# A change to a kernel

A Trainium2 kernel in Tile for eight cores. Each change is traced through the code before it is run; then its result is given, and at the end why.

## The inputs

From the reference program:

~~~python
D_MODEL = 1024
BATCH = 1
SEQ = 256
DEPTH = 2
HEAD_DIM = 64
HY_WIDTH = D_MODEL // 2
HY_ORDER = 2
HY_FILT_HIDDEN = 64
HY_POS_BANDS = 16
HY_EMB = 1 + 2 * HY_POS_BANDS
HY_FAST_DECAY_PCT = 0.3
HY_SLOW_DECAY_PCT = 1.5
HY_DECAY_TARGET = 1e-2
WINDOWS = (128, 512, 2048)
DILATIONS = (1, 4, 16)
N_GROUPS = 3
HEADS_PER_GROUP = 4
N_ATT_HEADS = N_GROUPS * HEADS_PER_GROUP
ATT_WIDTH = N_ATT_HEADS * HEAD_DIM
ATT_OUT = HEADS_PER_GROUP * HEAD_DIM
REL_BUCKETS = 32
REL_MAX_DISTANCE = 1024
D_FF = (8 * D_MODEL // 3) // 128 * 128
N_BRANCH = 2
IN_WIDTH = 3 * HY_WIDTH + 3 * ATT_WIDTH
EPS = 1e-6
NEG = -1e30
kernel_name = "hybrid_hyena_dilated_attn_macaron"
_first_inputs = setup_float32
_narrow_inputs = setup_float32
~~~

The reference program's inputs, by name, type and shape, before any split over the cores:

~~~text
x: bfloat16 [1, 256, 1024]
rel_bias: bfloat16 [32, 12]
ffn1_norm: bfloat16 [2, 1024]
ffn1_w_gate: bfloat16 [2, 1024, 2688]
ffn1_w_up: bfloat16 [2, 1024, 2688]
ffn1_w_down: bfloat16 [2, 2688, 1024]
mix_norm: bfloat16 [2, 1024]
w_in: bfloat16 [2, 1024, 3840]
w_gate: bfloat16 [2, 1024, 2048]
b_gate: bfloat16 [2, 2048]
hy_conv_w: bfloat16 [2, 3, 1536]
hy_conv_b: bfloat16 [2, 1536]
hy_filt_w1: bfloat16 [2, 33, 64]
hy_filt_b1: bfloat16 [2, 64]
hy_filt_w2: bfloat16 [2, 64, 64]
hy_filt_b2: bfloat16 [2, 64]
hy_filt_w3: bfloat16 [2, 64, 2048]
hy_skip: bfloat16 [2, 2, 512]
q_norm: bfloat16 [2, 64]
k_norm: bfloat16 [2, 64]
w_hy_proj: bfloat16 [2, 512, 1024]
w_at_proj: bfloat16 [2, 256, 1024]
w_out: bfloat16 [2, 1024, 1024]
ffn2_norm: bfloat16 [2, 1024]
ffn2_w_gate: bfloat16 [2, 1024, 2688]
ffn2_w_up: bfloat16 [2, 1024, 2688]
ffn2_w_down: bfloat16 [2, 2688, 1024]
~~~

## The kernel

This version passes the check below. Parts that the changes do not touch are left out, as marked.

~~~python
import math
import numpy as np
import concourse.bass as bass
from concourse import mybir
A3 = ("core_a", "core_b", "hbm")
BF = mybir.dt.bfloat16
F16 = mybir.dt.float16
F32 = mybir.dt.float32
AF = mybir.ActivationFunctionType
OP = mybir.AluOpType
AX = mybir.AxisListType
EPS = 1e-6
NEG = -1e30
ASC = 2.0 ** -6
GSC = 2.0 ** -5
def input_shard_spec():
    return {
        "ffn1_w_gate": (None, None, A3), "ffn1_w_up": (None, None, A3), "ffn1_w_down": (None, A3, None),
        "ffn2_w_gate": (None, None, A3), "ffn2_w_up": (None, None, A3), "ffn2_w_down": (None, A3, None),
        "w_hy_proj": (None, None, A3), "w_at_proj": (None, None, A3), "w_out": (None, None, A3),
    }
def _perm():
    return np.concatenate([np.arange(0, 256, 2), np.arange(1, 256, 2)])
def _bucket(rel):
    rel = np.asarray(rel)
    n = np.abs(rel)
    nf = np.maximum(n, 1).astype(np.float32)
    large = 8 + (np.log(nf / np.float32(8)) / np.float32(math.log(128.0)) * np.float32(8)).astype(np.int32)
    large = np.minimum(large, 15)
    return np.where(rel > 0, 16, 0) + np.where(n < 8, n, large)
def _constants():
# ... lines 32 to 45 left out
    fwd = fw.reshape(2, 128, 4, 128).transpose(1, 0, 2, 3)
# ... lines 47 to 57 left out
    eye = np.eye(128, dtype=np.float32)
# ... lines 59 to 67 left out
    return dict(msk=msk.astype(np.float16), zT=zT, dec=np.ascontiguousarray(dec2.astype(np.float16)),
                fwd=np.ascontiguousarray(fwd.astype(np.float16)), inv=np.ascontiguousarray(inv.astype(np.float16)),
                oh=np.ascontiguousarray(oh.reshape(33, 1280)).astype(np.float16),
                eye=np.ascontiguousarray(np.stack([eye, up, dn], 1)).astype(np.float16))
def kernel(tc, ins, outs):
    nc = tc.nc
    out = outs[0]
    pid = nc.partition_id()
    par = pid % 2
    omp = (pid + 1) % 2
    hd = pid // 2
    cst = {k: nc.inline_tensor(v, name="cst_" + k) for k, v in _constants().items()}
    V, S, G, T, SY = nc.vector, nc.scalar, nc.gpsimd, nc.tensor, nc.sync
    with tc.sbuf_pool(name="pers", bufs=1) as P, tc.sbuf_pool(name="work", bufs=2) as W, \
            tc.psum_pool(name="ps", bufs=8) as PSP, tc.tile_pool(name="dr", bufs=1, space=bass.MemoryType.DRAM) as DR:
        su_cm = tc.sbuf_pool(name="setup", bufs=1)
        SU = su_cm.__enter__()
        def ps(shape, dt=F32):
            return PSP.tile(shape, dt, name="ps", tag="ps")
        loads = []
        def load(out, in_, lag=3):
            ins_ = SY.dma_start(out=out, in_=in_)
            if len(loads) >= lag and len(loads) > 12:
                tc.add_manual_dep(ins_.ins, loads[-lag].name,
                                  mybir.DependencyInfo(mybir.DependencyClass.Sync, mybir.DependencyReason.DATA), reason="pace")
            loads.append(ins_.ins)
        S.preload_act_table_set("silu_and_others")
        nhalf = P.tile([128, 1], F32, name="nhalf")
        V.memset(nhalf[:], -0.5)
        def RSQ(o, i):
            G.tensor_tensor(o, i, nhalf[:].to_broadcast(list(i.shape)), OP.pow)
        xt = SU.tile([128, 2, 1024], BF, name="xt")
        xo = SU.tile([128, 2, 128], BF, name="xo")
        xsrc = ins["x"][0].rearrange("(i b) f -> i b f", b=2)
        for b in range(2):
            SY.dma_start(out=xt[:, b], in_=xsrc[:, b])
        eyes = P.tile([128, 3, 128], F16, name="eyes")
        SY.dma_start(out=eyes[:], in_=cst["eye"][:])
        eye, sup, sdn = eyes[:, 0, :], eyes[:, 1, :], eyes[:, 2, :]
        rows = SU.tile([64, 128], BF, name="rows")
        V.memset(rows[:], 0.0)
# ... lines 109 to 115 left out
        FW = {}
        for l in range(2):
            for n in ("ffn1", "ffn2"):
# ... lines 119 to 121 left out
                FW[n, l] = (P.tile([128, 8, 2, 336], BF, name=f"{n}gu{l}"), P.tile([128, 2, 1024], BF, name=f"{n}da{l}"),
                            P.tile([80, 1024], BF, name=f"{n}db{l}"))
        def load_gu(n, l, split):
            gu = FW[n, l][0]
            for j, w in enumerate(("gate", "up")):
                src = ins[f"{n}_w_{w}"][l].rearrange("(k p) f -> p k f", p=128)
                st = 8 // split
                for q in range(split):
                    load(gu[:, q * st:(q + 1) * st, j, :], src[:, q * st:(q + 1) * st])
        def load_d(n, l, split):
            gu, da, db = FW[n, l]
            d = ins[f"{n}_w_down"][l]
            if split == 1:
                load(da[:], d[0:256, :].rearrange("(j p) f -> p j f", p=128))
            else:
                for j in range(2):
                    load(da[:, j], d[j * 128:(j + 1) * 128, :])
            load(db[:], d[256:336, :])
        wi = [P.tile([128, 8, 768], BF, name=f"wi{l}") for l in range(2)]
        wgt = [P.tile([128, 8, 256], BF, name=f"wgt{l}") for l in range(2)]
        why = [P.tile([64, 8, 128], BF, name=f"why{l}") for l in range(2)]
        wat = [P.tile([64, 4, 128], BF, name=f"wat{l}") for l in range(2)]
        wo = [P.tile([128, 8, 128], BF, name=f"wo{l}") for l in range(2)]
        def load_wi(l, idx):
            src = ins["w_in"][l].rearrange("(k p) f -> p k f", p=128)
            cols = []
            for t in (0, 1, 2):
                cols.append((t * 512, pid * 64))
            for (t, g) in ((1, 0), (2, 0), (0, 0), (0, 1), (0, 2), (1, 1), (1, 2), (2, 1), (2, 2)):
                cols.append((1536 + t * 768 + g * 256, hd * 64))
            for i in idx:
                base, dyn = cols[i]
                load(wi[l][:, :, i * 64:(i + 1) * 64], src[:, :, base:base + 512 if i < 3 else base + 256][:, :, bass.ds(dyn, 64)])
        def load_wg(l):
            gsrc = ins["w_gate"][l].rearrange("(k p) f -> p k f", p=128)
            for t in range(2):
                for q in range(2):
                    load(wgt[l][:, q * 4:q * 4 + 4, t * 128:(t + 1) * 128],
                         gsrc[:, q * 4:q * 4 + 4, t * 1024:(t + 1) * 1024][:, :, bass.ds(pid * 128, 128)])
        def load_wp(l):
            load(wat[l][:], ins["w_at_proj"][l].rearrange("(c p) f -> p c f", p=64))
            load(why[l][:], ins["w_hy_proj"][l].rearrange("(c p) f -> p c f", p=64))
            src = ins["w_out"][l].rearrange("(k p) f -> p k f", p=128)
            for q in range(2):
                load(wo[l][:, q * 4:q * 4 + 4], src[:, q * 4:q * 4 + 4])
# ... lines 167 to 175 left out
        msk = SU.tile([64, 6], F16, name="msk")
        SY.dma_start(out=msk[:], in_=cst["msk"][:, :, bass.ds(pid, 1)].rearrange("p j o -> p (j o)"))
        load(FW["ffn1", 0][0][:, :, 1, :], ins["ffn1_w_up"][0].rearrange("(k p) f -> p k f", p=128))
        zT = SU.tile([33, 256], F32, name="zT")
        load(zT[:], cst["zT"][:])
        w1b = SU.tile([33, 2, 64], BF, name="w1b")
        load(w1b[:], ins["hy_filt_w1"].rearrange("l k h -> k l h"), 6)
        w2b = SU.tile([128, 64], BF, name="w2b")
        load(w2b[:], ins["hy_filt_w2"].rearrange("l k h -> (l k) h"), 6)
        fb = SU.tile([128, 2], BF, name="fb")
# ... lines 186 to 188 left out
        oh = SU.tile([33, 1280], F16, name="oh")
        load(oh[:], cst["oh"][:], 6)
        tab = SU.tile([33, 3], BF, name="tab")
        V.memset(tab[32:33, :], NEG)
        load(tab[0:32, :], ins["rel_bias"].rearrange("r (g h) -> r g h", h=4)[:, :, bass.ds(hd, 1)], 6)
        w3b = SU.tile([128, 4, 64], BF, name="w3b")
        load(w3b[:], ins["hy_filt_w3"].rearrange("l k (q c) -> (l k) q c", q=4)[:, :, bass.ds(pid * 64, 64)], 6)
        dec = SU.tile([128, 4, 64], F16, name="dec")
        load(dec[:], cst["dec"].rearrange("p b d c -> p (b d) c")[:, :, bass.ds(pid * 64, 64)], 6)
        crow = SU.tile([1, 22, 64], BF, name="crow")
        cbrow = P.tile([1, 6, 64], BF, name="cbrow")
        load(crow[:, 0:18, :], ins["hy_conv_w"].rearrange("l a (t c) -> (l a t) c", t=3).unsqueeze(0)[:, :, bass.ds(pid * 64, 64)], 6)
        load(crow[:, 18:22, :], ins["hy_skip"].rearrange("l o c -> (l o) c").unsqueeze(0)[:, :, bass.ds(pid * 64, 64)], 6)
        load(cbrow[:], ins["hy_conv_b"].rearrange("l (t c) -> (l t) c", t=3).unsqueeze(0)[:, :, bass.ds(pid * 64, 64)], 6)
        load_wi(0, (3, 4, 0, 1, 2, 5, 6, 7, 8, 9, 10, 11))
        fwd = P.tile([128, 2, 4, 128], F16, name="fwd")
        load(fwd[:], cst["fwd"][:])
        inv = P.tile([128, 4, 256], F16, name="inv")
        load(inv[:], cst["inv"][:])
        load_wg(0)
        load_wp(0)
# ... lines 210 to 213 left out
        load_wi(1, (3, 4, 0, 1, 2, 5, 6, 7, 8, 9, 10, 11))
        load_wg(1)
        load_wp(1)
        ones = P.tile([128, 128], BF, name="ones")
        V.memset(ones[:], 1.0)
        onesd = P.tile([128, 1], BF, name="onesd")
        V.memset(onesd[:], 1.0 / 1024)
        eyeb = P.tile([128, 128], BF, name="eyeb")
        V.tensor_copy(eyeb[:], eye)
        pw = ps([128, 512])
        for n in range(11):
            T.matmul(pw[:], eyeb[:], xt[:, 0, 0:512], start=True, stop=True)
        hT = SU.tile([128, 2, 8, 128], F16, name="hT")
        h0s = []
        yg = P.tile([128, 2, 8, 128], F16, name="yg")
        for b in range(2):
            ss = SU.tile([128, 1], F32, name="ss0", bufs=2)
            S.activation(yg[:, b].bitcast(BF).rearrange("p r f -> p (r f)"), xt[:, b, :], AF.Square, accum_out=ss[:])
            V.tensor_scalar(ss[:], ss[:], 1.0 / 1024, EPS, OP.mult, OP.add)
            RSQ(ss[:], ss[:])
            h0 = SU.tile([128, 1024], F16, name="h0", bufs=2)
            V.tensor_scalar_mul(h0[:], xt[:, b, :], ss[:])
            h0s.append(h0)
        pcol = ps([128, 64], BF)
        T.transpose(pcol[:], rows[:], eyeb[0:64, 0:64])
        colv = P.tile([128, 64], F32, name="colv")
        V.tensor_copy(colv[:], pcol[:])
        g0 = colv[:, rowix["ffn1_norm", 0]:rowix["ffn1_norm", 0] + 8]
        for b in range(2):
            pt = ps([128, 8, 128], F16)
            for k in range(8):
                T.transpose(pt[:, k, :], h0s[b][:, k * 128:(k + 1) * 128], eye)
            V.tensor_tensor(hT[:, b, 0:6], pt[:, 0:6], g0[:, 0:6].unsqueeze(2).to_broadcast([128, 6, 128]), OP.mult)
            for k in (6, 7):
                S.activation(hT[:, b, k], pt[:, k], AF.Copy, scale=g0[:, k:k + 1])
        RS = 0.5 / ASC
        NS = 42
        xg = {i: P.tile([128, 2, 8, 128], F16, name=f"xg{i}") for i in range(1, 4)}
        xg[4], xg[5] = xg[1], xg[2]
        ssg = {i: P.tile([128, 2, 8], F32, name=f"ssg{i}") for i in range(1, 6)}
        a2 = {}
        for i in range(4):
            a2[i] = P.tile([128, 2, 8, 128], F16, name=f"a2{i}") if i < 2 else a2[i - 2]
        hyr = P.tile([64, 8, 256], F16, name="hyr")
        atr = P.tile([64, 8, 128], F16, name="atr")
        og = xg[3][:].bitcast(BF)
        shared = [t[:] for t in [xg[1], xg[2], xg[3]] + list(ssg.values()) + [a2[0], a2[1], hyr, atr, yg]]
        cc_cm = tc.collective(replica_groups=[list(range(8))], shared_outs=shared, sems=NS)
        cc = cc_cm.__enter__()
        nsem = [0]
        def bcast(dst, src, acq, **kw):
            s = cc.sems[nsem[0]]
            nsem[0] += 1
            inc = cc.remote_dma_broadcast_einops(dst, src, remote_sem=s, **kw)
            cc.wait_inc(s, inc, acquire=[acq])
        bgh = P.tile([128, 4], F32, name="bgh")
        gqk = P.tile([128, 2, 2], F32, name="gqk")
        gcur = P.tile([128, 5, 3], F32, name="gcur")
        xres = P.tile([128, 256], F32, name="xres")
        xrg = P.tile([128, 256], F32, name="xrg")
        def setup_cols():
            i0 = rowix["bg", 0]
            V.tensor_scalar_mul(bgh[:], colv[:, i0:i0 + 4], 0.5)
            for t, n in enumerate(("q_norm", "k_norm")):
                V.tensor_scalar_mul(gqk[:, :, t], colv[:, rowix[n]:rowix[n] + 2], 0.125 if t == 0 else 1.0)
            pown = ps([128, 6])
            sel = SU.tile([64, 128], BF, name="sel")
            V.tensor_copy(sel[:], rows[:])
            T.matmul(pown[:], sel[:], msk[:], start=True, stop=True)
            for q, sc in enumerate((GSC, GSC * RS, GSC * 0.5)):
                V.tensor_scalar_mul(gcur[:, :, q], pown[:, 0:5], sc)
            for b in range(2):
# ... lines 286 to 289 left out
        def send_x(i, b, pr, scale, q, wm=0):
            bs = slice(b * 128, (b + 1) * 128)
            x16 = W.tile([128, 128], F16, name="x16")
            V.scalar_tensor_tensor(x16[:], pr[:], gcur[:, i - 1, q:q + 1], xrg[:, bs], OP.mult, OP.add)
            bcast(xg[i][:, b], x16[:], xg[i][:, b], repeat="R p f -> S p R f")
            if wm:
                warm(x16[:], wm)
            V.scalar_tensor_tensor(xres[:, bs], pr[:], scale, xres[:, bs], OP.mult, OP.add)
            sq = W.tile([128, 128], BF, name="sq")
            S.activation(sq[:], xres[:, bs], AF.Square)
            pm = ps([128, 1])
            T.matmul(pm[:], sq[:], onesd[:], start=True, stop=True)
            sc = W.tile([128, 1], F32, name="sc")
            V.tensor_copy(sc[:], pm[:])
            bcast(ssg[i][:, b], sc[:], ssg[i][:, b], repeat="R p f -> S p (R f)")
            if i < 5:
                S.activation(xrg[:, bs], xres[:, bs], AF.Copy, scale=gcur[:, i, 0:1])
        def reduce_x(fi, b, i):
            pr = ps([128, 128])
            for R in range(8):
                T.matmul(pr[:], eye, a2[fi][:, b, R, :], start=(R == 0), stop=(R == 7))
            send_x(i, b, pr, RS, 1)
        def bcast_row(col, dst, mul):
            dgn = W.tile([128, 128], F16, name="dgn")
            V.tensor_scalar(dgn[:], eye, col, mul, OP.mult, OP.mult)
            pb = ps([128, 128])
            T.matmul(pb[:], ones[:], dgn[:], start=True, stop=True)
            V.tensor_copy(dst, pb[:])
        def norm_col(i, b):
            ms = W.tile([128, 1], F32, name="ms")
            V.reduce_sum(ms[:], ssg[i][:, b], AX.X)
            V.tensor_scalar(ms[:], ms[:], EPS, None, OP.add)
            RSQ(ms[:], ms[:])
            return ms
        BL = ((0, 128), (128, 128), (256, 80))
        class FF:
            def __init__(self, n, l, b, fi, rhs, norm=None):
                self.w = FW[n, l]
                self.b, self.fi, self.rhs, self.norm = b, fi, rhs, norm
                self.pg = {}
                self.rb = None
                self.act = W.tile([128, 3, 128], F16, name="act")
            def gu(self, j, qs=(0, 1)):
                o, m = BL[j]
                if j not in self.pg:
                    self.pg[j] = ps([128, 2, 128])
                pg = self.pg[j]
                for q in qs:
                    for k in range(8):
                        T.matmul(pg[0:m, q, :], self.w[0][:, k, q, o:o + m], self.rhs[:, k, :], start=(k == 0), stop=(k == 7))
            def col(self):
                self.ms = norm_col(*self.norm)
            def bc(self):
                self.rb = W.tile([128, 128], F32, name="rb")
                bcast_row(self.ms[:], self.rb[:], 1.0 / GSC)
            def acts(self, j):
                o, m = BL[j]
                pg, rb, act = self.pg[j], self.rb, self.act
                s = W.tile([128, 128], F16, name="s")
                if rb is None:
                    S.activation(s[0:m], pg[0:m, 0, :], AF.Silu)
                    V.scalar_tensor_tensor(act[0:m, j, :], pg[0:m, 1, :], ASC, s[0:m], OP.mult, OP.mult)
                else:
                    gr = W.tile([128, 128], F16, name="gr")
                    ur = W.tile([128, 128], F16, name="ur")
                    V.tensor_tensor(gr[0:m], pg[0:m, 0, :], rb[0:m], OP.mult)
                    S.activation(s[0:m], gr[0:m], AF.Silu)
                    V.scalar_tensor_tensor(ur[0:m], pg[0:m, 1, :], ASC, rb[0:m], OP.mult, OP.mult)
                    V.tensor_tensor(act[0:m, j, :], s[0:m], ur[0:m], OP.mult)
            def down(self):
                _, da, db = self.w
                act = self.act
                part = W.tile([128, 8, 128], F16, name="part")
                for hf in range(2):
                    pd = ps([128, 4, 128])
                    for o in range(4):
                        c = (hf * 4 + o) * 128
                        for j in range(2):
                            T.matmul(pd[:, o, :], da[:, j, c:c + 128], act[:, j, :], start=(j == 0), stop=False)
                        T.matmul(pd[:, o, :], db[:, c:c + 128], act[0:80, 2, :], start=False, stop=True)
                    if hf == 0:
                        S.activation(part[:, 0:4, :], pd[:], AF.Copy)
                    else:
                        V.tensor_copy(part[:, 4:8, :], pd[:])
                bcast(a2[self.fi][:, self.b], part[:], a2[self.fi][:, self.b], rearrange="R p S f -> S p R f")
        def table(name):
            tc.keep_in_program_order(S.preload_act_table_set(name))
        def warm(stat, n):
            pw = ps([128, 512])
            for _ in range(n):
                T.matmul(pw[0:stat.shape[1], :], stat, fwd[0:stat.shape[0], 0].rearrange("p a f -> p (a f)"), start=True, stop=True)
        cvw = [P.tile([128, 3, 192], F16, name=f"cw{l}") for l in range(2)]
        gt = P.tile([128, 2, 4, 256], F16, name="gt")
        bt = P.tile([128, 512], BF, name="bt")
        def filters():
            w1f = SU.tile([33, 2, 64], F32, name="w1f")
            V.tensor_copy(w1f[:], w1b[:])
            w2f = SU.tile([128, 64], F32, name="w2f")
            V.tensor_copy(w2f[:], w2b[:])
            fbf = SU.tile([128, 2], F32, name="fbf")
            V.tensor_copy(fbf[:], fb[:])
            MAG = 12582912.0
            def sin_of(pm, bias, dst):
                a = SU.tile([128, 256], F32, name="sa")
                nn = SU.tile([128, 256], F32, name="sn")
                V.tensor_scalar(a[:], pm[:], bias, None, OP.add)
                V.tensor_scalar(nn[:], a[:], 1.0 / (2 * math.pi), MAG, OP.mult, OP.add)
                V.tensor_scalar(nn[:], nn[:], MAG, -2 * math.pi, OP.subtract, OP.mult)
                V.tensor_tensor(a[:], a[:], nn[:], OP.add)
                V.tensor_scalar(a[:], a[:], 3.14159, -3.14159, OP.min, OP.max)
                S.activation(dst, a[:], AF.Sin)
# ... lines 401 to 403 left out
            h1 = SU.tile([128, 256], F32, name="h1")
# ... lines 405 to 410 left out
            h2 = SU.tile([128, 256], F16, name="h2")
            sin_of(pm2, fbf[:, 1:2], h2[:])
            yield
            kd = SU.tile([128, 2, 2, 2, 2, 64], F16, name="kd")
# ... lines 415 to 421 left out
            sqk = SU.tile([128, 2, 2, 2, 2, 64], BF, name="sqk")
# ... lines 423 to 425 left out
            for hf in range(2):
                n = 0
                for tb in range(2):
                    for d in range(2):
                        T.matmul(pss[:, hf:hf + 1], sqk[:, tb, d, hf].rearrange("p o c -> p (o c)"), ones[:, 0:1], start=(n == 0), stop=(n == 3))
                        n += 1
            rsc = SU.tile([128, 2], F32, name="rsc")
            V.tensor_scalar(rsc[:], pss[:], EPS, None, OP.add)
            RSQ(rsc[:], rsc[:])
            pmn = SU.tile([128, 2, 2, 256], F16, name="pmn")
            kf = kd[:].rearrange("p t d l o c -> p t d (l o c)")
            V.tensor_tensor(pmn[:, 0], kf[:, :, 0, :], kf[:, :, 1, :], OP.add)
            V.tensor_tensor(pmn[:, 1], kf[:, :, 0, :], kf[:, :, 1, :], OP.subtract)
            rs = SU.tile([128, 256], F32, name="rs")
            for hf in range(2):
                bcast_row(rsc[:, hf:hf + 1], rs[:, hf * 128:(hf + 1) * 128], 1.0 / 256)
            skb = SU.tile([128, 256], F32, name="skb")
            for n0, n1 in ((0, 512), (512, 1024), (1024, 1408)):
                pb = ps([128, 512])
                T.matmul(pb[:, 0:n1 - n0], ones[0:1, :], crow[:].rearrange("p a c -> p (a c)")[:, n0:n1], start=True, stop=True)
                for l in range(2):
                    a, e = max(n0, l * 576), min(n1, l * 576 + 576)
                    if a < e:
                        S.activation(cvw[l][:].rearrange("p a c -> p (a c)")[:, a - l * 576:e - l * 576], pb[:, a - n0:e - n0], AF.Copy)
                if n1 == 1408:
                    V.tensor_scalar_mul(skb[:], pb[:, 1152 - n0:1408 - n0], 1.0 / 256)
            yield
            for fbk in range(4):
                pf = ps([128, 256])
                ri = fbk // 2
                for tb in range(2):
                    T.matmul(pf[:], fwd[:, tb, fbk, :], pmn[:, ri, tb, :], start=(tb == 0), stop=(tb == 1))
                if ri == 0:
                    V.tensor_tensor(gt[:, 0, fbk, :], pf[:], rs[:], OP.mult)
                    V.tensor_tensor(gt[:, 0, fbk, :], gt[:, 0, fbk, :], skb[:], OP.add)
                    S.activation(gt[:, 0, fbk + 2, :], gt[:, 0, fbk, :], AF.Copy)
                else:
                    V.tensor_tensor(gt[:, 1, fbk - 2, :], pf[:], rs[:], OP.mult)
                    S.activation(gt[:, 1, fbk, :], gt[:, 1, fbk - 2, :], AF.Copy, scale=-1.0)
            yield
        def bias_table():
            trep = SU.tile([128, 1280], BF, name="trep")
            for n, (n0, n1, g) in enumerate(((0, 512, 0), (512, 768, 0), (768, 1024, 1), (1024, 1280, 2))):
                pb = ps([128, 512])
                T.matmul(pb[:, 0:n1 - n0], tab[:, g:g + 1].to_broadcast([33, 128]), oh[:, n0:n1], start=True, stop=True)
                if n % 2:
                    V.tensor_copy(trep[:, n0:n1], pb[:, 0:n1 - n0])
                else:
                    S.activation(trep[:, n0:n1], pb[:, 0:n1 - n0], AF.Copy)
            scr = DR.tile([128 * 1280], BF, name="scr")
            S.dma_start(out=scr[:].rearrange("(p f) -> p f", p=128), in_=trep[:])
            return scr
        def bias_load(scr):
            fl = scr[0:128 * 1279].rearrange("(i w) -> i w", w=1279)
            S.dma_start(out=bt[:, 0:256].rearrange("p (a w) -> p a w", a=2),
                        in_=fl[:, bass.ds(omp * 256 + 127, 512)].rearrange("p (a w) -> p a w", a=2)[:, :, 0:128])
            for c in (3, 4):
                S.dma_start(out=bt[:, (c - 1) * 128:c * 128], in_=fl[:, c * 256 + 127:c * 256 + 255])
        def mixer(l, i, MX, early):
            X = xg[i]
            wiw, wgw = wi[l], wgt[l]
            pkv = ps([128, 2, 128])
            phy = ps([128, 2, 192])
            def kvhy(b):
                for k in range(8):
                    T.matmul(pkv[:, b, :], X[:, b, k, :], wiw[:, k, 192:320], start=(k == 0), stop=(k == 7))
                for k in range(8):
                    T.matmul(phy[:, b, :], X[:, b, k, :], wiw[:, k, 0:192], start=(k == 0), stop=(k == 7))
            kvhy(0)
            early()
            xp = MX.tile([128, 8, 128], F16, name="xp", bufs=1)
            V.tensor_copy(xp[:], X[:, bass.ds(par, 1)].rearrange("p o k t -> p (o k) t"))
            kvhy(1)
            pow_ = ps([128, 448])
            for k in range(8):
                T.matmul(pow_[:], xp[:, k, :], wiw[:, k, 320:768], start=(k == 0), stop=(k == 7))
            mst = MX.tile([128, 2], F32, name="mst", bufs=1)
            V.reduce_sum(mst[:], ssg[i][:], AX.X)
            V.tensor_scalar(mst[:], mst[:], EPS, GSC * GSC, OP.add, OP.mult)
            rt = MX.tile([128, 2], F32, name="rt", bufs=1)
            S.activation(rt[:], mst[:], AF.Ln)
            S.activation(rt[:], rt[:], AF.Exp, scale=-0.5)
            mo = MX.tile([128, 2], F32, name="mo", bufs=1)
            V.tensor_copy(mo[:, 0:1], mst[:, bass.ds(par, 1)])
            V.tensor_copy(mo[:, 1:2], rt[:, bass.ds(par, 1)])
            eo = MX.tile([128, 3], F32, name="eo", bufs=1)
            V.tensor_scalar_mul(eo[:, 0:1], mo[:, 0:1], EPS)
            V.tensor_scalar_mul(eo[:, 1:3], mst[:], EPS)
            hp = MX.tile([128, 2, 192], F16, name="hp", bufs=1)
            for b in range(2):
                S.activation(hp[:, b, :], phy[:, b, :], AF.Copy, scale=rt[:, b:b + 1])
            qsq = MX.tile([128, 7, 64], F32, name="qsq", bufs=1)
            S.activation(qsq[:, 5:7, :], pkv[:, :, 0:64], AF.Square)
            S.activation(qsq[:, 0:5, :], pow_[:, 0:320].rearrange("p (h d) -> p h d", d=64), AF.Square)
            hw = MX.tile([128, 3, 2, 192], F16, name="hw", bufs=1)
            for tap in range(3):
                V.tensor_tensor(hw[:, tap], hp[:], cvw[l][:, tap:tap + 1, :].to_broadcast([128, 2, 192]), OP.mult)
            ssq = MX.tile([128, 7], F32, name="ssq", bufs=1)
            V.reduce_sum(ssq[:], qsq[:], AX.X)
            rq = MX.tile([128, 7], F32, name="rq", bufs=1)
            V.tensor_scalar(rq[:, 0:5], ssq[:, 0:5], 1.0 / 64, eo[:, 0:1], OP.mult, OP.add)
            V.scalar_tensor_tensor(rq[:, 5:7], ssq[:, 5:7], 1.0 / 64, eo[:, 1:3], OP.mult, OP.add)
            S.activation(rq[:], rq[:], AF.Ln)
            S.activation(rq[:], rq[:], AF.Exp, scale=-0.5)
            pgt = {}
            def gates(t):
                pg = ps([128, 2, 128])
                for b in range(2):
                    for k in range(8):
                        T.matmul(pg[:, b, :], wgw[:, k, t * 128:(t + 1) * 128], X[:, b, k, :], start=(k == 0), stop=(k == 7))
                pgt[t] = pg
            gates(1)
            pc = ps([128, 2, 192])
            for b in range(2):
                mats = [(eye, hw[:, 1, b]), (eye, hw[:, 2, 1] if b == 0 else hw[:, 0, 0]), (sup, hw[:, 0, 1]) if b == 0 else (sdn, hw[:, 2, 0])]
                T.matmul(pc[:, b, :], ones[0:1, :], cbrow[:, l * 3:l * 3 + 3].rearrange("p a c -> p (a c)"), start=True, stop=False)
                for n, (m, rr) in enumerate(mats):
                    T.matmul(pc[:, b, :], m, rr, start=False, stop=(n == 2))
            qk = MX.tile([128, 7, 64], F16, name="qk", bufs=1)
            V.tensor_tensor(qk[:, 5:7, :], pkv[:, :, 0:64], rq[:, 5:7].unsqueeze(2).to_broadcast([128, 2, 64]), OP.mult)
            V.tensor_tensor(qk[:, 0:5, :], pow_[:, 0:320].rearrange("p (h d) -> p h d", d=64), rq[:, 0:5].unsqueeze(2).to_broadcast([128, 5, 64]), OP.mult)
            pt = ps([64, 7, 128], F16)
            for j in (5, 6, 0, 1, 2, 3, 4):
                T.transpose(pt[:, j, :], qk[:, j, :], eye)
            hc = MX.tile([128, 2, 192], F16, name="hc", bufs=1)
            S.activation(hc[:], pc[:], AF.Copy)
            qt = MX.tile([64, 7, 128], F16, name="qt", bufs=1)
            V.tensor_scalar_mul(qt[:, 0:3, :], pt[:, 0:3, :], gqk[0:64, l, 0:1])
            S.activation(qt[:, 3:7, :], pt[:, 3:7, :], AF.Copy, scale=gqk[0:64, l, 1:2])
            psc = ps([128, 512])
            T.matmul(psc[:], eyeb[:], bt[:], start=True, stop=False, skip_group_check=True)
            z = hc[:, :, 0:64]
            def dft(z):
                pu = ps([128, 4, 64])
                for fbk in range(4):
                    for b in range(2):
                        T.matmul(pu[:, fbk, :], fwd[:, b, fbk, :], z[:, b, :], start=(b == 0), stop=(b == 1))
                return pu
            def mulf(pu, o):
                tt = MX.tile([128, 2, 4, 64], F16, name="tt", bufs=2)
                c0 = (l * 2 + o) * 64
                for n in range(2):
                    V.tensor_tensor(tt[:, n], pu[:], gt[:, n, :, c0:c0 + 64], OP.mult)
                return tt
            def idft(tt):
                pv = ps([128, 2, 64])
                for b in range(2):
                    bs = slice(b * 128, (b + 1) * 128)
                    n = 0
                    for tn in range(2):
                        for fbk in range(4):
                            fi = fbk if tn == 0 else (fbk + 2) % 4
                            T.matmul(pv[:, b, :], inv[:, fi, bs], tt[:, tn, fbk, :], start=(n == 0), stop=(n == 7))
                            n += 1
                return pv
            def gate(pv, o):
                zn = MX.tile([128, 2, 64], F16, name="zn", bufs=2)
                V.tensor_tensor(zn[:], pv[:], hc[:, :, 64 * (o + 1):64 * (o + 2)], OP.mult)
                return zn[:]
            pu = dft(z)
            T.matmul(psc[:, 0:256], qt[:, 0, :], qt[:, 5:7, :].rearrange("p a t -> p (a t)"), start=False, stop=False, skip_group_check=True)
            T.matmul(psc[:, 256:384], qt[:, 1, :], qt[:, 3, :], start=False, stop=False, skip_group_check=True)
            T.matmul(psc[:, 384:512], qt[:, 2, :], qt[:, 4, :], start=False, stop=True, skip_group_check=True)
            gates(0)
            vv = MX.tile([128, 4, 64], F16, name="vv", bufs=1)
            S.activation(vv[:, 2:4, :], pow_[:, 320:448].rearrange("p (h d) -> p h d", d=64), AF.Copy, scale=mo[:, 1:2])
            nm = MX.tile([128, 1], F32, name="nm", bufs=1)
            V.tensor_reduce(nm[:], psc[:], AX.X, OP.max, negate=True)
            pr = MX.tile([128, 512], F16, name="pr", bufs=1)
            den = MX.tile([128, 1], F32, name="den", bufs=1)
            S.activation(pr[:], psc[:], AF.Exp, bias=nm[:], accum_out=den[:])
            tt = mulf(pu, 0)
            V.reciprocal(den[:], den[:])
            dg = MX.tile([128, 128], F16, name="dg", bufs=1)
            V.tensor_scalar_mul(dg[:], eye, den[:])
            table("silu_and_others")
            for b in range(2):
                S.activation(vv[:, b, :], pkv[:, b, 64:128], AF.Copy, scale=rt[:, b:b + 1])
            rbm = MX.tile([128, 256], F32, name="rbm", bufs=1)
            for b in range(2):
                dgn = W.tile([128, 128], F16, name="dgn")
                V.tensor_scalar_mul(dgn[:], eye, rt[:, b:b + 1])
                pb = ps([128, 128])
                T.matmul(pb[:], ones[:], dgn[:], start=True, stop=True)
                V.tensor_copy(rbm[:, b * 128:(b + 1) * 128], pb[:])
            pv = idft(tt)
            ppt = ps([128, 4, 128])
            for j in range(4):
                T.matmul(ppt[:, j, :], pr[:, j * 128:(j + 1) * 128], dg[:], start=True, stop=True)
            z = gate(pv, 0)
            prt = MX.tile([128, 4, 128], F16, name="prt", bufs=1)
            S.activation(prt[:], ppt[:], AF.Copy)
            pu = dft(z)
            tt = mulf(pu, 1)
# ... lines 620 to 622 left out
            ya = MX.tile([64, 128], F16, name="ya", bufs=1)
            S.activation(ya[:], pya[:], AF.Copy)
            bcast(atr[:], ya[:], atr[:], repeat="R p f -> S p R f")
            pv = idft(tt)
            z = gate(pv, 1)
# ... lines 628 to 630 left out
            zt = MX.tile([64, 256], F16, name="zt", bufs=1)
# ... lines 632 to 634 left out
            tg = MX.tile([128, 2, 256], F32, name="tg", bufs=1)
# ... lines 636 to 641 left out
            yb = MX.tile([128, 256], F32, name="yb", bufs=1)
            V.scalar_tensor_tensor(yb[:], tg[:, 1, :], 1.0, pat[:], OP.add, OP.mult)
            y16 = MX.tile([128, 256], F16, name="y16", bufs=1)
            for b in range(2):
# ... lines 646 to 649 left out
                ya2 = MX.tile([128, 128], F32, name="ya2", bufs=2)
# ... lines 651 to 654 left out
            for b in range(2):
                px = ps([128, 128])
                for k in range(8):
                    T.matmul(px[:], wo[l][:, k, :], yg[:, b, k, :], start=(k == 0), stop=(k == 7))
                send_x(i + 1, b, px, 0.5, 2, 7 if b else 0)
        setup_cols()
        flt = filters()
        F = [FF("ffn1", 0, b, 0, hT[:, b]) for b in range(2)]
        for b in range(2):
            for j in range(3):
                F[b].gu(j, (0,))
        next(flt)
        for j in range(3):
            F[0].gu(j, (1,))
            F[0].acts(j)
        next(flt)
        for j in range(3):
            F[1].gu(j, (1,))
            F[1].acts(j)
        F[0].down()
        F[1].down()
        scr = bias_table()
        reduce_x(0, 0, 1)
        next(flt)
        mx_cm = tc.sbuf_pool(name="mixp", bufs=1)
        MX = mx_cm.__enter__()
        table("natural_log_exp_and_others")
        def early0():
            reduce_x(0, 1, 1)
            bias_load(scr)
            next(flt)
            next(flt)
        mixer(0, 1, MX, early0)
        load_gu("ffn2", 1, 2)
        load_d("ffn2", 1, 2)
        F = [FF("ffn2", 0, b, 1, xg[2][:, b], (2, b)) for b in range(2)]
        H = [FF("ffn1", 1, b, 2, xg[3][:, b], (3, b)) for b in range(2)]
        def first(f):
            f.gu(0)
            f.col()
            f.gu(1)
            f.bc()
            f.acts(0)
            f.acts(1)
            f.gu(2)
            f.acts(2)
# ... lines 701 to 729 left out
        H[1].acts(2)
        reduce_x(2, 0, 4)
        H[1].down()
        table("natural_log_exp_and_others")
        mixer(1, 4, MX, lambda: reduce_x(2, 1, 4))
        F = [FF("ffn2", 1, b, 3, xg[5][:, b], (5, b)) for b in range(2)]
        first(F[0])
        F[1].gu(0)
# ... lines 738 to 745 left out
        eyr = P.tile([128, 128], F16, name="eyr")
        V.tensor_scalar_mul(eyr[:], eye, 1.0 / RS)
        osrc = out[0].rearrange("(i b) f -> i b f", b=2)
        def final(b):
            xl = W.tile([128, 128], F16, name="xl")
            V.tensor_copy(xl[:], xres[:, b * 128:(b + 1) * 128])
            po = ps([128, 128])
            T.matmul(po[:], xl[:], eyr[:], start=True, stop=False)
            for R in range(8):
                T.matmul(po[:], a2[3][:, b, R, :], eye, start=False, stop=(R == 7))
            ob = W.tile([128, 128], BF, name="ob")
            S.activation(ob[:], po[:], AF.Copy, scale=RS)
            bcast(og[:, b], ob[:], og[:, b], repeat="R p f -> S p R f")
# ... lines 759 to 767 left out
~~~

## The check

Each version is built for the chip and then run in the instruction-level simulator with its race detector on. The run must end, and the outputs must be finite and agree with the reference within bounds. A version can fail by a data race, a semaphore race, a deadlock, NaN or inf, wrong values, a read of memory that it has not written, or a refusal by the build. The simulator fills memory that was never written with NaN and refuses most reads of bytes that still belong to an earlier tile. Tile gives a tile its slot at its first write; tiles of one tag take their slots in the order in which the code first writes them, while other ready work may be reordered; a deadlock over slots is found when the kernel is built. The race detector takes semaphore waits and drains, with what follows from them, as order. Queue order serves between TensorE's matmuls and transposes, except in the row-tile case below; on another engine it does not order a compute instruction's write after an earlier compute instruction's read, whatever the distance. It also counts as data races, when nothing orders them, two engines on one PSUM bank and 32-partition quadrant, reads included; two matmuls from different row tiles of one tiling mode into one bank and quadrant; and two Pool instructions in which different Q7 cores both read or both write the same 16 partitions, the cores being counted from each operand's start partition. A wait on an engine's compute instruction covers its earlier compute instructions. Most reads of SBUF or PSUM bytes last written under another tensor's name are refused, padding included.

## Change 1, to the kernel above

~~~diff
--- before.py
+++ after.py
@@ -85,15 +85,22 @@
         def ps(shape, dt=F32):
             return PSP.tile(shape, dt, name="ps", tag="ps")
         loads = []
-        def load(out, in_, lag=3):
+        def load(out, in_, lag=4):
             ins_ = SY.dma_start(out=out, in_=in_)
             if len(loads) >= lag and len(loads) > 12:
                 tc.add_manual_dep(ins_.ins, loads[-lag].name,
                                   mybir.DependencyInfo(mybir.DependencyClass.Sync, mybir.DependencyReason.DATA), reason="pace")
             loads.append(ins_.ins)
+        def pin(i):
+            return tc.keep_in_program_order(i)
         S.preload_act_table_set("silu_and_others")
         nhalf = P.tile([128, 1], F32, name="nhalf")
-        V.memset(nhalf[:], -0.5)
+        pin(V.memset(nhalf[:], -0.5))
+        ones = P.tile([128, 512], BF, name="ones")
+        V.memset(ones[:], 1.0)
+        pw = ps([128, 512])
+        for n in range(11):
+            T.matmul(pw[:], ones[:, 0:128], ones[:], start=True, stop=True)
         def RSQ(o, i):
             G.tensor_tensor(o, i, nhalf[:].to_broadcast(list(i.shape)), OP.pow)
         xt = SU.tile([128, 2, 1024], BF, name="xt")
@@ -214,21 +221,37 @@
         load_wi(1, (3, 4, 0, 1, 2, 5, 6, 7, 8, 9, 10, 11))
         load_wg(1)
         load_wp(1)
-        ones = P.tile([128, 128], BF, name="ones")
-        V.memset(ones[:], 1.0)
         onesd = P.tile([128, 1], BF, name="onesd")
         V.memset(onesd[:], 1.0 / 1024)
         eyeb = P.tile([128, 128], BF, name="eyeb")
         V.tensor_copy(eyeb[:], eye)
-        pw = ps([128, 512])
-        for n in range(11):
-            T.matmul(pw[:], eyeb[:], xt[:, 0, 0:512], start=True, stop=True)
+        RS = 0.5 / ASC
+        NS = 42
+        xg = {i: P.tile([128, 2, 8, 128], F16, name=f"xg{i}") for i in range(1, 4)}
+        xg[4], xg[5] = xg[1], xg[2]
+        ssg = {i: P.tile([128, 2, 8], F32, name=f"ssg{i}") for i in range(1, 6)}
+        a2 = {}
+        for i in range(4):
+            a2[i] = P.tile([128, 2, 8, 128], F16, name=f"a2{i}") if i < 2 else a2[i - 2]
+        hyr = P.tile([64, 8, 256], F16, name="hyr")
+        atr = P.tile([64, 8, 128], F16, name="atr")
+        yg = P.tile([128, 2, 8, 128], F16, name="yg")
+        og = xg[3][:].bitcast(BF)
+        shared = [t[:] for t in [xg[1], xg[2], xg[3]] + list(ssg.values()) + [a2[0], a2[1], hyr, atr, yg]]
+        cc_cm = tc.collective(replica_groups=[list(range(8))], shared_outs=shared, sems=NS)
+        cc = cc_cm.__enter__()
+        nsem = [0]
+        def bcast(dst, src, acq, **kw):
+            s = cc.sems[nsem[0]]
+            nsem[0] += 1
+            inc = cc.remote_dma_broadcast_einops(dst, src, remote_sem=s, **kw)
+            cc.wait_inc(s, inc, acquire=[acq])
+        gt = P.tile([128, 2, 4, 256], F16, name="gt")
         hT = SU.tile([128, 2, 8, 128], F16, name="hT")
         h0s = []
-        yg = P.tile([128, 2, 8, 128], F16, name="yg")
         for b in range(2):
             ss = SU.tile([128, 1], F32, name="ss0", bufs=2)
-            S.activation(yg[:, b].bitcast(BF).rearrange("p r f -> p (r f)"), xt[:, b, :], AF.Square, accum_out=ss[:])
+            S.activation(gt[:, b].bitcast(BF).rearrange("p r f -> p (r f)"), xt[:, b, :], AF.Square, accum_out=ss[:])
             V.tensor_scalar(ss[:], ss[:], 1.0 / 1024, EPS, OP.mult, OP.add)
             RSQ(ss[:], ss[:])
             h0 = SU.tile([128, 1024], F16, name="h0", bufs=2)
@@ -246,26 +269,6 @@
             V.tensor_tensor(hT[:, b, 0:6], pt[:, 0:6], g0[:, 0:6].unsqueeze(2).to_broadcast([128, 6, 128]), OP.mult)
             for k in (6, 7):
                 S.activation(hT[:, b, k], pt[:, k], AF.Copy, scale=g0[:, k:k + 1])
-        RS = 0.5 / ASC
-        NS = 42
-        xg = {i: P.tile([128, 2, 8, 128], F16, name=f"xg{i}") for i in range(1, 4)}
-        xg[4], xg[5] = xg[1], xg[2]
-        ssg = {i: P.tile([128, 2, 8], F32, name=f"ssg{i}") for i in range(1, 6)}
-        a2 = {}
-        for i in range(4):
-            a2[i] = P.tile([128, 2, 8, 128], F16, name=f"a2{i}") if i < 2 else a2[i - 2]
-        hyr = P.tile([64, 8, 256], F16, name="hyr")
-        atr = P.tile([64, 8, 128], F16, name="atr")
-        og = xg[3][:].bitcast(BF)
-        shared = [t[:] for t in [xg[1], xg[2], xg[3]] + list(ssg.values()) + [a2[0], a2[1], hyr, atr, yg]]
-        cc_cm = tc.collective(replica_groups=[list(range(8))], shared_outs=shared, sems=NS)
-        cc = cc_cm.__enter__()
-        nsem = [0]
-        def bcast(dst, src, acq, **kw):
-            s = cc.sems[nsem[0]]
-            nsem[0] += 1
-            inc = cc.remote_dma_broadcast_einops(dst, src, remote_sem=s, **kw)
-            cc.wait_inc(s, inc, acquire=[acq])
         bgh = P.tile([128, 4], F32, name="bgh")
         gqk = P.tile([128, 2, 2], F32, name="gqk")
         gcur = P.tile([128, 5, 3], F32, name="gcur")
@@ -304,16 +307,16 @@
             bcast(ssg[i][:, b], sc[:], ssg[i][:, b], repeat="R p f -> S p (R f)")
             if i < 5:
                 S.activation(xrg[:, bs], xres[:, bs], AF.Copy, scale=gcur[:, i, 0:1])
-        def reduce_x(fi, b, i):
+        def reduce_x(fi, b, i, wm=0):
             pr = ps([128, 128])
             for R in range(8):
                 T.matmul(pr[:], eye, a2[fi][:, b, R, :], start=(R == 0), stop=(R == 7))
-            send_x(i, b, pr, RS, 1)
+            send_x(i, b, pr, RS, 1, wm)
         def bcast_row(col, dst, mul):
             dgn = W.tile([128, 128], F16, name="dgn")
             V.tensor_scalar(dgn[:], eye, col, mul, OP.mult, OP.mult)
             pb = ps([128, 128])
-            T.matmul(pb[:], ones[:], dgn[:], start=True, stop=True)
+            T.matmul(pb[:], ones[:, 0:128], dgn[:], start=True, stop=True)
             V.tensor_copy(dst, pb[:])
         def norm_col(i, b):
             ms = W.tile([128, 1], F32, name="ms")
@@ -377,9 +380,8 @@
         def warm(stat, n):
             pw = ps([128, 512])
             for _ in range(n):
-                T.matmul(pw[0:stat.shape[1], :], stat, fwd[0:stat.shape[0], 0].rearrange("p a f -> p (a f)"), start=True, stop=True)
+                T.matmul(pw[0:stat.shape[1], :], stat, ones[0:stat.shape[0], :], start=True, stop=True)
         cvw = [P.tile([128, 3, 192], F16, name=f"cw{l}") for l in range(2)]
-        gt = P.tile([128, 2, 4, 256], F16, name="gt")
         bt = P.tile([128, 512], BF, name="bt")
         def filters():
             w1f = SU.tile([33, 2, 64], F32, name="w1f")
@@ -442,7 +444,7 @@
             skb = SU.tile([128, 256], F32, name="skb")
             for n0, n1 in ((0, 512), (512, 1024), (1024, 1408)):
                 pb = ps([128, 512])
-                T.matmul(pb[:, 0:n1 - n0], ones[0:1, :], crow[:].rearrange("p a c -> p (a c)")[:, n0:n1], start=True, stop=True)
+                T.matmul(pb[:, 0:n1 - n0], ones[0:1, 0:128], crow[:].rearrange("p a c -> p (a c)")[:, n0:n1], start=True, stop=True)
                 for l in range(2):
                     a, e = max(n0, l * 576), min(n1, l * 576 + 576)
                     if a < e:
@@ -477,10 +479,10 @@
             return scr
         def bias_load(scr):
             fl = scr[0:128 * 1279].rearrange("(i w) -> i w", w=1279)
-            S.dma_start(out=bt[:, 0:256].rearrange("p (a w) -> p a w", a=2),
-                        in_=fl[:, bass.ds(omp * 256 + 127, 512)].rearrange("p (a w) -> p a w", a=2)[:, :, 0:128])
+            pin(S.dma_start(out=bt[:, 0:256].rearrange("p (a w) -> p a w", a=2),
+                        in_=fl[:, bass.ds(omp * 256 + 127, 512)].rearrange("p (a w) -> p a w", a=2)[:, :, 0:128]))
             for c in (3, 4):
-                S.dma_start(out=bt[:, (c - 1) * 128:c * 128], in_=fl[:, c * 256 + 127:c * 256 + 255])
+                pin(S.dma_start(out=bt[:, (c - 1) * 128:c * 128], in_=fl[:, c * 256 + 127:c * 256 + 255]))
         def mixer(l, i, MX, early):
             X = xg[i]
             wiw, wgw = wi[l], wgt[l]
@@ -496,9 +498,6 @@
             xp = MX.tile([128, 8, 128], F16, name="xp", bufs=1)
             V.tensor_copy(xp[:], X[:, bass.ds(par, 1)].rearrange("p o k t -> p (o k) t"))
             kvhy(1)
-            pow_ = ps([128, 448])
-            for k in range(8):
-                T.matmul(pow_[:], xp[:, k, :], wiw[:, k, 320:768], start=(k == 0), stop=(k == 7))
             mst = MX.tile([128, 2], F32, name="mst", bufs=1)
             V.reduce_sum(mst[:], ssg[i][:], AX.X)
             V.tensor_scalar(mst[:], mst[:], EPS, GSC * GSC, OP.add, OP.mult)
@@ -511,22 +510,29 @@
             eo = MX.tile([128, 3], F32, name="eo", bufs=1)
             V.tensor_scalar_mul(eo[:, 0:1], mo[:, 0:1], EPS)
             V.tensor_scalar_mul(eo[:, 1:3], mst[:], EPS)
+            qsq = MX.tile([128, 7, 64], F32, name="qsq", bufs=1)
+            ssq = MX.tile([128, 7], F32, name="ssq", bufs=1)
+            rq = MX.tile([128, 7], F32, name="rq", bufs=1)
+            qk = MX.tile([128, 7, 64], F16, name="qk", bufs=1)
+            S.activation(qsq[:, 5:7, :], pkv[:, :, 0:64], AF.Square)
+            V.reduce_sum(ssq[:, 5:7], qsq[:, 5:7], AX.X)
+            V.scalar_tensor_tensor(rq[:, 5:7], ssq[:, 5:7], 1.0 / 64, eo[:, 1:3], OP.mult, OP.add)
+            pow_ = ps([128, 448])
+            for k in range(8):
+                T.matmul(pow_[:], xp[:, k, :], wiw[:, k, 320:768], start=(k == 0), stop=(k == 7))
+            S.activation(qsq[:, 0:5, :], pow_[:, 0:320].rearrange("p (h d) -> p h d", d=64), AF.Square)
+            V.reduce_sum(ssq[:, 0:5], qsq[:, 0:5], AX.X)
+            V.tensor_scalar(rq[:, 0:5], ssq[:, 0:5], 1.0 / 64, eo[:, 0:1], OP.mult, OP.add)
+            S.activation(rq[:], rq[:], AF.Ln)
+            S.activation(rq[:], rq[:], AF.Exp, scale=-0.5)
+            V.tensor_tensor(qk[:, 5:7, :], pkv[:, :, 0:64], rq[:, 5:7].unsqueeze(2).to_broadcast([128, 2, 64]), OP.mult)
+            V.tensor_tensor(qk[:, 0:5, :], pow_[:, 0:320].rearrange("p (h d) -> p h d", d=64), rq[:, 0:5].unsqueeze(2).to_broadcast([128, 5, 64]), OP.mult)
             hp = MX.tile([128, 2, 192], F16, name="hp", bufs=1)
             for b in range(2):
-                S.activation(hp[:, b, :], phy[:, b, :], AF.Copy, scale=rt[:, b:b + 1])
-            qsq = MX.tile([128, 7, 64], F32, name="qsq", bufs=1)
-            S.activation(qsq[:, 5:7, :], pkv[:, :, 0:64], AF.Square)
-            S.activation(qsq[:, 0:5, :], pow_[:, 0:320].rearrange("p (h d) -> p h d", d=64), AF.Square)
+                pin(S.activation(hp[:, b, :], phy[:, b, :], AF.Copy, scale=rt[:, b:b + 1]))
             hw = MX.tile([128, 3, 2, 192], F16, name="hw", bufs=1)
             for tap in range(3):
-                V.tensor_tensor(hw[:, tap], hp[:], cvw[l][:, tap:tap + 1, :].to_broadcast([128, 2, 192]), OP.mult)
-            ssq = MX.tile([128, 7], F32, name="ssq", bufs=1)
-            V.reduce_sum(ssq[:], qsq[:], AX.X)
-            rq = MX.tile([128, 7], F32, name="rq", bufs=1)
-            V.tensor_scalar(rq[:, 0:5], ssq[:, 0:5], 1.0 / 64, eo[:, 0:1], OP.mult, OP.add)
-            V.scalar_tensor_tensor(rq[:, 5:7], ssq[:, 5:7], 1.0 / 64, eo[:, 1:3], OP.mult, OP.add)
-            S.activation(rq[:], rq[:], AF.Ln)
-            S.activation(rq[:], rq[:], AF.Exp, scale=-0.5)
+                pin(V.tensor_tensor(hw[:, tap], hp[:], cvw[l][:, tap:tap + 1, :].to_broadcast([128, 2, 192]), OP.mult))
             pgt = {}
             def gates(t):
                 pg = ps([128, 2, 128])
@@ -535,18 +541,15 @@
                         T.matmul(pg[:, b, :], wgw[:, k, t * 128:(t + 1) * 128], X[:, b, k, :], start=(k == 0), stop=(k == 7))
                 pgt[t] = pg
             gates(1)
+            pt = ps([64, 7, 128], F16)
+            for j in (5, 6, 0, 1, 2, 3, 4):
+                T.transpose(pt[:, j, :], qk[:, j, :], eye)
             pc = ps([128, 2, 192])
             for b in range(2):
                 mats = [(eye, hw[:, 1, b]), (eye, hw[:, 2, 1] if b == 0 else hw[:, 0, 0]), (sup, hw[:, 0, 1]) if b == 0 else (sdn, hw[:, 2, 0])]
-                T.matmul(pc[:, b, :], ones[0:1, :], cbrow[:, l * 3:l * 3 + 3].rearrange("p a c -> p (a c)"), start=True, stop=False)
+                T.matmul(pc[:, b, :], ones[0:1, 0:128], cbrow[:, l * 3:l * 3 + 3].rearrange("p a c -> p (a c)"), start=True, stop=False)
                 for n, (m, rr) in enumerate(mats):
                     T.matmul(pc[:, b, :], m, rr, start=False, stop=(n == 2))
-            qk = MX.tile([128, 7, 64], F16, name="qk", bufs=1)
-            V.tensor_tensor(qk[:, 5:7, :], pkv[:, :, 0:64], rq[:, 5:7].unsqueeze(2).to_broadcast([128, 2, 64]), OP.mult)
-            V.tensor_tensor(qk[:, 0:5, :], pow_[:, 0:320].rearrange("p (h d) -> p h d", d=64), rq[:, 0:5].unsqueeze(2).to_broadcast([128, 5, 64]), OP.mult)
-            pt = ps([64, 7, 128], F16)
-            for j in (5, 6, 0, 1, 2, 3, 4):
-                T.transpose(pt[:, j, :], qk[:, j, :], eye)
             hc = MX.tile([128, 2, 192], F16, name="hc", bufs=1)
             S.activation(hc[:], pc[:], AF.Copy)
             qt = MX.tile([64, 7, 128], F16, name="qt", bufs=1)
@@ -590,23 +593,23 @@
             vv = MX.tile([128, 4, 64], F16, name="vv", bufs=1)
             S.activation(vv[:, 2:4, :], pow_[:, 320:448].rearrange("p (h d) -> p h d", d=64), AF.Copy, scale=mo[:, 1:2])
             nm = MX.tile([128, 1], F32, name="nm", bufs=1)
-            V.tensor_reduce(nm[:], psc[:], AX.X, OP.max, negate=True)
+            pin(V.tensor_reduce(nm[:], psc[:], AX.X, OP.max, negate=True))
             pr = MX.tile([128, 512], F16, name="pr", bufs=1)
             den = MX.tile([128, 1], F32, name="den", bufs=1)
             S.activation(pr[:], psc[:], AF.Exp, bias=nm[:], accum_out=den[:])
             tt = mulf(pu, 0)
-            V.reciprocal(den[:], den[:])
+            pin(V.reciprocal(den[:], den[:]))
             dg = MX.tile([128, 128], F16, name="dg", bufs=1)
-            V.tensor_scalar_mul(dg[:], eye, den[:])
+            pin(V.tensor_scalar_mul(dg[:], eye, den[:]))
             table("silu_and_others")
             for b in range(2):
                 S.activation(vv[:, b, :], pkv[:, b, 64:128], AF.Copy, scale=rt[:, b:b + 1])
             rbm = MX.tile([128, 256], F32, name="rbm", bufs=1)
             for b in range(2):
                 dgn = W.tile([128, 128], F16, name="dgn")
-                V.tensor_scalar_mul(dgn[:], eye, rt[:, b:b + 1])
+                pin(V.tensor_scalar_mul(dgn[:], eye, rt[:, b:b + 1]))
                 pb = ps([128, 128])
-                T.matmul(pb[:], ones[:], dgn[:], start=True, stop=True)
+                T.matmul(pb[:], ones[:, 0:128], dgn[:], start=True, stop=True)
                 V.tensor_copy(rbm[:, b * 128:(b + 1) * 128], pb[:])
             pv = idft(tt)
             ppt = ps([128, 4, 128])
@@ -667,20 +670,20 @@
         for j in range(3):
             F[0].gu(j, (1,))
             F[0].acts(j)
-        next(flt)
         for j in range(3):
             F[1].gu(j, (1,))
             F[1].acts(j)
         F[0].down()
         F[1].down()
+        next(flt)
         scr = bias_table()
-        reduce_x(0, 0, 1)
+        reduce_x(0, 0, 1, 6)
         next(flt)
         mx_cm = tc.sbuf_pool(name="mixp", bufs=1)
         MX = mx_cm.__enter__()
         table("natural_log_exp_and_others")
         def early0():
-            reduce_x(0, 1, 1)
+            reduce_x(0, 1, 1, 6)
             bias_load(scr)
             next(flt)
             next(flt)
@@ -731,7 +734,7 @@
         reduce_x(2, 0, 4)
         H[1].down()
         table("natural_log_exp_and_others")
-        mixer(1, 4, MX, lambda: reduce_x(2, 1, 4))
+        mixer(1, 4, MX, lambda: reduce_x(2, 1, 4, 4))
         F = [FF("ffn2", 1, b, 3, xg[5][:, b], (5, b)) for b in range(2)]
         first(F[0])
         F[1].gu(0)
~~~

### Trace

1. The hunks, in order.
 - `load`: default lag 3 becomes 4. `pin` is new. The `nhalf` memset is pinned. `ones` grows to [128, 512] and moves to the top, with 11 warm-up matmuls on `ones` into tag `ps`.
 - Old `ones` and the old warm-up on `eyeb`/`xt` go. `xg`, `ssg`, `a2`, `hyr`, `atr`, `yg`, `og`, the collective and `bcast` move up; `gt` moves up. The Square scratch output goes from `yg` to `gt`.
 - The old position of that block is removed.
 - `reduce_x` gains `wm`; `bcast_row` slices `ones[:, 0:128]`.
 - `warm` streams `ones` instead of `fwd`; the old `gt` line goes.
 - In `filters`, `crow` uses `ones[0:1, 0:128]`.
 - `bias_load`: three ACT-queue DMAs pinned.
 - `mixer`: `pow_` comes later; `qsq`, `ssq`, `rq`, `qk` come earlier, with the reduction split; `pt` comes before `pc`; pins on `hp`, `hw`, `nm`, `den`, `dg`, `dgn`.
 - The second `next(flt)` moves behind the two `down()` calls; `wm` is 6, 6 and 4.

2. Pacing. With lag 4, the test `len(loads) >= lag and len(loads) > 12` gives load 13 (index 13) an edge from index 9, and the last from the one four back. Each edge points to an earlier load on the SP queue, so no cycle can form. Data readiness does not rest on it, because readers take their own dependency on the DMA.

3. New `ones`. `V.memset(ones[:], 1.0)` writes all 512 columns of 128 partitions before `T.matmul(pw[:], ones[:, 0:128], ones[:], ...)`. Stationary is 128×128 and moving is 128×512 bf16; the output is 512 fp32 = 2048 bytes, one bank. Each of the 11 matmuls has start=True and `pw` is never read. The Trainium skill limits one matmul output to one bank, which is met exactly.

4. Does any old use of `ones[:]` now become 512 columns wide as a stationary operand? `bcast_row`, the `crow` product, the `pc` bias row and the `rbm` product are all sliced to 0:128. The `pss` product uses `ones[:, 0:1]`. No printed stationary use is left unsliced. Lines 286-289 and most of 620-654, among others, are left out, so a use there cannot be judged.

5. `warm` operands. In the printed call `stat` is `x16[:]`, fp16 [128, 128]; moving is `ones[0:128, :]`, bf16 [128, 512]; the output is `pw[0:128, :]`. Is an fp16/bf16 mix refused? `bcast_row` multiplies bf16 `ones` by fp16 `dgn` and `pown` multiplies bf16 `sel` by fp16 `msk`, both in the passing code, so the two-byte mix builds. `ones` is written at the top, hence defined.

6. Scratch in `gt`. `gt[:, b]` is [128, 4, 256] fp16; the bitcast and rearrange give 1024 bf16 elements, matching `xt[:, b, :]`. Could stale squares be read by `mulf`? It reads `gt[:, n, :, c0:c0+64]` for all four blocks. In `filters`, fbk=0 writes gt[0,0] and gt[0,2]; fbk=1 writes gt[0,1] and gt[0,3]; fbk=2 writes gt[1,0] and gt[1,2]; fbk=3 writes gt[1,1] and gt[1,3]. All 8 blocks are rewritten, each source before its copy. Same tile, same name; the write-after-write from ScalarE to VectorE is tracked by Tile. Nothing stale survives.

7. Collective opened earlier. The list `shared` names the same tiles. Is a shared buffer now written locally after the opening? The one early local writer was the Square into `yg`, and it now targets `gt`. In printed code the remaining accesses are `bcast` destinations, each followed by `cc.wait_inc(s, inc, acquire=[acq])`, and reads after them. `nsem` still counts calls in program order; no hunk adds, drops or swaps a `bcast`, so NS=42 is undisturbed.

8. Generator. Before: nexts stood after the first gu loop, after F[0] acts, after the first `reduce_x`, and twice in `early0`: five. After: the same five, with the second behind the downs. Segment order is unchanged. Could a segment's PSUM tile starve `down`? Six `pg` tiles are live after the gu loops, so two slots remain. By `F[0].down()` all acts have read their `pg`, freeing six; the two `pd` tiles of each down fit. A tile that hidden segment 1 carried over its yield would occupy one slot, leaving at least one for pds taken in turn. `bias_table` reads `tab` and `oh`, not filter output.

9. Warm-up in `reduce_x`. Order of `ps` first writes: `pr`, `pw`, `pm`. `pw` waits for `x16`, which waits for `pr` and earlier values only. In `early0`, `pkv` and `phy` are held, so 2+3 = 5 of 8 at most, plus filter banks whose releases precede. `x16` is read by TensorE and the broadcast DMA; bufs=2 reuse waits for both. No wait points forward.

10. Mixer arithmetic. `qsq[:, 5:7]` is written by Square from `pkv` after both `kvhy` calls, then `V.reduce_sum(ssq[:, 5:7], qsq[:, 5:7], AX.X)` gives [128, 2], then `rq[:, 5:7]` with `eo[:, 1:3]`, which is written above. `qsq[:, 0:5]` follows `pow_`, then `ssq[:, 0:5]` and `rq[:, 0:5]`. Only then do Ln and Exp run on all seven columns, and `qk` is formed in two parts covering 0 to 6. Formulas equal the former ones, and every read has a writer ahead of it.

11. Mixer banks. First writes: `pkv`, `phy`, `pow_`, gate 1, `pt`, `pc`: six live. `phy` is freed by `hp`, `pt` by `qt`, `pc` by `hc`. `psc`, `pu` and gate 0 then come with `pkv`, `pow_`, gate 1 live: six. Does `pt` before `pc` make a loop? `pt` needs `qk`, which needs `pkv`, `pow_` and `rq`, none of which needs `pc`; `pc` needs `hw`, which needs `hp`, `rt` and `cvw`. Acyclic. Distinct live tiles sit in distinct banks; shared-tile accesses are ordered by Tile.

12. Pins. On ScalarE: table loads, `bias_load` DMAs, then `hp`. On VectorE: `nhalf`, three `hw`, `nm`, `den`, `dg`, two `dgn`. Each pinned instruction depends on instructions earlier in the text: `bias_load` on `scr`, `hw` on `hp`, `nm` on `psc`, `den` on the Exp. Program order is itself a valid order, and same-tag first writes follow it, so the chain closes without a cycle. The argument type is the instruction, as in `table`.

13. Space. Growth is 384 more bf16 columns, 768 bytes per partition; `gt` and the shared tiles only change position. Lines 119-121 decide how many feed-forward weight sets exist, so the total cannot be formed.

14. Weighing. No fault follows from the printed lines. The riskiest new access is the Square scratch into `gt`, closed by the eight block writes in `filters` before `mulf`. Left over are unseen uses of `ones[:]` and the unformed space total. The forecast is that the version passes.

Verdict before the run: it passes the check (chance of passing: 83 in 100).

### Result

The version passed the check.

## Why change 1 passed

A near version produced NaN or inf:

~~~text
concourse.bass_interp.WorkerFailure: Worker process crashed during simulation: 1 (exit code 1), 2 (exit code 1), 3 (exit code 1), 4 (exit code 1), 5 (exit code 1), 6 (exit code 1), 7 (exit code 1), 8 (exit code 1)
Worker 1 raised bass_rust.NonfiniteError: zn_1830 has 97 nonfinite elements, 1.18408203125%
(The other workers' errors are in this exception's `raised`, and on stderr.)
~~~

From that version to this one:

~~~diff
--- before.py
+++ after.py
@@ -247,9 +247,10 @@
             inc = cc.remote_dma_broadcast_einops(dst, src, remote_sem=s, **kw)
             cc.wait_inc(s, inc, acquire=[acq])
+        gt = P.tile([128, 2, 4, 256], F16, name="gt")
         hT = SU.tile([128, 2, 8, 128], F16, name="hT")
         h0s = []
         for b in range(2):
             ss = SU.tile([128, 1], F32, name="ss0", bufs=2)
-            S.activation(wi[1][:, b * 2:b * 2 + 2, 0:512], xt[:, b, :].rearrange("p (a f) -> p a f", a=2), AF.Square, accum_out=ss[:])
+            S.activation(gt[:, b].bitcast(BF).rearrange("p r f -> p (r f)"), xt[:, b, :], AF.Square, accum_out=ss[:])
             V.tensor_scalar(ss[:], ss[:], 1.0 / 1024, EPS, OP.mult, OP.add)
             RSQ(ss[:], ss[:])
@@ -382,5 +383,4 @@
                 T.matmul(pw[0:stat.shape[1], :], stat, ones[0:stat.shape[0], :], start=True, stop=True)
         cvw = [P.tile([128, 3, 192], F16, name=f"cw{l}") for l in range(2)]
-        gt = P.tile([128, 2, 4, 256], F16, name="gt")
         bt = P.tile([128, 512], BF, name="bt")
         def filters():
~~~

The place most likely to break was the throw-away output of the first Square. The passing line is `S.activation(gt[:, b].bitcast(BF).rearrange("p r f -> p (r f)"), xt[:, b, :], AF.Square, accum_out=ss[:])`. It stands after the `load_wi`, `load_wg` and `load_wp` calls of both layers in the code, so its scratch must be a buffer that is fully written again before it is read. `gt` is: `filters` writes its blocks in pairs, `gt[:, 0, fbk, :]` with `gt[:, 0, fbk + 2, :]` for fbk 0 and 1, and `gt[:, 1, fbk - 2, :]` with `gt[:, 1, fbk, :]` for fbk 2 and 3. That is all eight blocks, before `mulf` reads them.

The near version squared into `wi[1][:, b * 2:b * 2 + 2, 0:512]`. `load_wi(1, ...)` stands earlier in the code, so Tile orders these squares after the weight loads. Over both trips they replace k 0 to 3, columns 0:512, of layer 1's `w_in` with squares of `x`, and nothing printed loads them again. `kvhy` and `pow_` of `mixer(1, 4, ...)` then multiply by them. The message names `zn_1830`, the `zn` tile of `gate`, with 97 nonfinite elements. Likely the oversized projections overflow fp16 in the layer-1 Hyena chain; the message does not give the layer or the first overflow.

The trace in hindsight. The forecast was right. Step 6 decided it: eight `gt` blocks, all rewritten before `mulf`. The run agrees.
Step 2 passes over the loads that give 6 as their lag: their edge goes six back, not four, but still to an earlier load.
Step 12's lists hold for the first mixer: table loads also follow `hp`, and the second mixer repeats `hp` and the VectorE pins from `hw` on, without the `bias_load` DMAs; all stand in program order, so the chain stays acyclic.
Step 11's six live tiles recount correctly, as do step 13's 768 bytes (384 × 2).
Steps 4, 8 and 13 rested partly on left-out lines; the pass settles their doubts about wide `ones`, starved slots and space. It settles nothing on a chip.

To carry over. When a throw-away output is pointed at a long-lived tile, check in the code's order whether the tile's real data is written after the scratch and covers all of it before the first read; scratch written after the load destroys the data, in proper order and without a race.
